# Gated block of short convolution, bidirectional retention and feed-forward network

A Trainium2 kernel in Tile, and a series of changes to it. Each change is traced through the code, then its result is given.

The kernel keeps activations on chip and streams packed weight pieces by DMA into `stage`, from which each half is split into a rounded `hi` and a remainder `lo` tile; `Chunk()` hands the pieces out in `PLAN` order. TensorE forms every large product as three matmuls in `mm3`, accumulating in eight one-bank PSUM tiles, while ScalarE and VectorE evict, apply gates, decay tables and norms. The row scale of the first two RMS norms is not applied to the inputs but folded into evictions through `rtok`, `rrow`, `r2b` and the scaled `rcs`. Retention is computed per head as full 512 by 512 scores times a decay table, then normalized, gated and projected into `yacc`. Tile derives all waits from tile accesses and gives out the slots of the `big`, `t512` and `bank` tags.

## The reference

~~~python
import jax, jax.numpy as jnp
from jax import lax
import numpy as np
D_MODEL = 1024
BATCH = 1
SEQ = 512
DEPTH = 1
CONV_WIDTH = D_MODEL
CONV_K = 3
RET_HEADS = 4
RET_QK_DIM = D_MODEL // RET_HEADS
RET_V_DIM = 2 * RET_QK_DIM
RET_QK = RET_HEADS * RET_QK_DIM
RET_V = RET_HEADS * RET_V_DIM
CHUNK = 128
ROPE_BASE = 10000.0
D_FF = -(-8 * D_MODEL // (3 * 256)) * 256
EPS = 1e-6
IN_SIZES = (CONV_WIDTH, CONV_WIDTH, CONV_WIDTH, RET_QK, RET_QK, RET_V, RET_V, D_MODEL, D_MODEL)
N_IN = sum(IN_SIZES)
kernel_name = "hybrid_shortconv_retention_gated_block"
def rmsnorm(x, g):
    xf = x.astype(jnp.float32)
    y = xf * lax.rsqrt(jnp.mean(xf * xf, axis=-1, keepdims=True) + EPS)
    return (y * g.astype(jnp.float32)).astype(x.dtype)
def rotary(t):
    s, d = t.shape[1], t.shape[-1]
    pos = jnp.arange(s, dtype=jnp.float32)
    freqs = ROPE_BASE ** (-jnp.arange(0, d, 2, dtype=jnp.float32) / d)
    ang = pos[:, None] * freqs[None, :]
    cos = jnp.cos(ang)[None, :, None, :]
    sin = jnp.sin(ang)[None, :, None, :]
    t1, t2 = t[..., : d // 2], t[..., d // 2:]
    return jnp.concatenate([t1 * cos - t2 * sin, t1 * sin + t2 * cos], axis=-1)
def retention_chunkwise(q, k, v, log_gamma, strict):
    b, h, s, dk = q.shape
    dv = v.shape[-1]
    n_chunks = s // CHUNK
    def chunks(t):
        return jnp.moveaxis(t.reshape(b, h, n_chunks, CHUNK, t.shape[-1]), 2, 0)
    idx = jnp.arange(CHUNK, dtype=jnp.float32)
    diff = idx[:, None] - idx[None, :]
    mask = (diff > 0) if strict else (diff >= 0)
    lg = log_gamma[:, None, None]
    intra_decay = jnp.where(mask[None], jnp.exp(jnp.maximum(diff, 0.0)[None] * lg), 0.0)
    xi = jnp.exp((idx + 1.0)[None, :] * log_gamma[:, None])[..., None]
    zeta = jnp.exp((CHUNK - 1.0 - idx)[None, :] * log_gamma[:, None])[..., None]
    chunk_decay = jnp.exp(CHUNK * log_gamma)[:, None, None]
    def step(state, qkv):
        qc, kc, vc = qkv
        scores = jnp.einsum('bhcd,bhmd->bhcm', qc, kc) * intra_decay
        inner = jnp.einsum('bhcm,bhme->bhce', scores, vc)
        cross = jnp.einsum('bhcd,bhde->bhce', qc, state) * xi
        state = chunk_decay * state + jnp.einsum('bhcd,bhce->bhde', kc * zeta, vc)
        return state, inner + cross
    state0 = jnp.zeros((b, h, dk, dv), jnp.float32)
    _, out = lax.scan(step, state0, (chunks(q), chunks(k), chunks(v)))
    return jnp.moveaxis(out, 0, 2).reshape(b, h, s, dv)
def setup_inputs(seed: int = 0) -> dict:
    key = jax.random.key(seed)
    ks = jax.random.split(key, 16)
    f32 = jnp.float32
    def normal(k, shape, scale):
        return jax.random.normal(k, shape, f32) * scale
    def gain(k, shape):
        return 1.0 + 0.05 * jax.random.normal(k, shape, f32)
    base_logit = jnp.log(2.0 ** (5.0 + jnp.arange(RET_HEADS, dtype=f32)) - 1.0)
    return {
        "x": jax.random.normal(ks[0], (BATCH, SEQ, D_MODEL), f32),
        "g_mix": gain(ks[1], (DEPTH, D_MODEL)),
        "w_in": normal(ks[2], (DEPTH, D_MODEL, N_IN), D_MODEL ** -0.5),
        "w_conv": normal(ks[3], (DEPTH, CONV_K, CONV_WIDTH), CONV_K ** -0.5),
        "dec_f": base_logit[None] + 0.01 * jax.random.normal(ks[4], (DEPTH, RET_HEADS), f32),
        "dec_b": base_logit[None] + 0.01 * jax.random.normal(ks[5], (DEPTH, RET_HEADS), f32),
        "g_ret": gain(ks[6], (DEPTH, RET_V)),
        "w_a_out": normal(ks[7], (DEPTH, CONV_WIDTH, D_MODEL), CONV_WIDTH ** -0.5),
        "w_r_out": normal(ks[8], (DEPTH, RET_V, D_MODEL), RET_V ** -0.5),
        "w_o": normal(ks[9], (DEPTH, D_MODEL, D_MODEL), D_MODEL ** -0.5),
        "g_ffn": gain(ks[10], (DEPTH, D_MODEL)),
        "w_ff_gate": normal(ks[11], (DEPTH, D_MODEL, D_FF), D_MODEL ** -0.5),
        "w_ff_up": normal(ks[12], (DEPTH, D_MODEL, D_FF), D_MODEL ** -0.5),
        "w_ff_down": normal(ks[13], (DEPTH, D_FF, D_MODEL), D_FF ** -0.5),
        "g_final": gain(ks[14], (D_MODEL,)),
    }
def reference(x, g_mix, w_in, w_conv, dec_f, dec_b, g_ret, w_a_out, w_r_out, w_o,
              g_ffn, w_ff_gate, w_ff_up, w_ff_down, g_final):
    b, s, _ = x.shape
    dt = x.dtype
    split_points = [int(p) for p in np.cumsum(IN_SIZES)[:-1]]
    for l in range(DEPTH):
        h = rmsnorm(x, g_mix[l])
        proj = h @ w_in[l]
        xc, gb, gc, q, k, v, g_sw, gate_a, gate_r = jnp.split(proj, split_points, axis=-1)
        u = gc * xc
        u_pad = jnp.pad(u, ((0, 0), (CONV_K // 2, CONV_K // 2), (0, 0)))
        conv = u_pad[:, 0:s] * w_conv[l, 0]
        for tap in range(1, CONV_K):
            conv = conv + u_pad[:, tap:tap + s] * w_conv[l, tap]
        y_a = (gb * conv) @ w_a_out[l]
        qf = rotary(q.reshape(b, s, RET_HEADS, RET_QK_DIM).astype(jnp.float32)) * (RET_QK_DIM ** -0.5)
        kf = rotary(k.reshape(b, s, RET_HEADS, RET_QK_DIM).astype(jnp.float32))
        vf = v.reshape(b, s, RET_HEADS, RET_V_DIM).astype(jnp.float32)
        qf, kf, vf = (jnp.transpose(t, (0, 2, 1, 3)) for t in (qf, kf, vf))
        lg_f = jax.nn.log_sigmoid(dec_f[l].astype(jnp.float32))
        lg_b = jax.nn.log_sigmoid(dec_b[l].astype(jnp.float32))
        ret_f = retention_chunkwise(qf, kf, vf, lg_f, strict=False)
        ret_b = jnp.flip(retention_chunkwise(jnp.flip(qf, 2), jnp.flip(kf, 2), jnp.flip(vf, 2),
                                             lg_b, strict=True), 2)
        ret = ret_f + ret_b
        mu = jnp.mean(ret, axis=-1, keepdims=True)
        var = jnp.mean(jnp.square(ret - mu), axis=-1, keepdims=True)
        ret = (ret - mu) * lax.rsqrt(var + EPS)
        ret = jnp.transpose(ret, (0, 2, 1, 3)).reshape(b, s, RET_V) * g_ret[l].astype(jnp.float32)
        y_r = (ret.astype(dt) * jax.nn.silu(g_sw)) @ w_r_out[l]
        merged = jax.nn.sigmoid(gate_a) * y_a + jax.nn.sigmoid(gate_r) * y_r
        x = x + merged @ w_o[l]
        h2 = rmsnorm(x, g_ffn[l])
        x = x + (jax.nn.silu(h2 @ w_ff_gate[l]) * (h2 @ w_ff_up[l])) @ w_ff_down[l]
    return rmsnorm(x, g_final)
_drawn_inputs = setup_inputs
def setup_inputs(seed=0):
    import zlib
    import numpy as np
    out = dict(_drawn_inputs(seed))
    spreads = {}
    factors = {'g_ret': 3.725}
    for name, (base, spread) in spreads.items():
        noise = np.random.default_rng([zlib.crc32(name.encode()), seed]).standard_normal(out[name].shape)
        drawn = base * np.exp(spread * noise) if base else spread * noise
        out[name] = __import__('jax').numpy.asarray(drawn.astype(out[name].dtype))
    for name, factor in factors.items():
        out[name] = (out[name] * factor).astype(out[name].dtype)
    return out
~~~

## The kernel

This version passes the check below.

~~~python
from contextlib import ExitStack
import numpy as np
import concourse.bacc as bacc
import concourse.bass as bass
import concourse.tile as tile
from concourse import mybir
from concourse._compat import with_exitstack
from concourse.bass_utils import run_bass_kernel_spmd
from concourse.masks import make_identity
F32 = mybir.dt.float32
F32R = mybir.dt.float32r
AF = mybir.ActivationFunctionType
ALU = mybir.AluOpType
P = 128
D = 1024
S = 512
KD = D // P
NB = S // P
HEADS = 4
QK = 256
VD = 512
FF = 2816
NFB = FF // P
EPS = 1e-6
C_XC, C_GB, C_GC, C_Q, C_K, C_V, C_G, C_GA, C_GR = (
    0, 1024, 2048, 3072, 4096, 5120, 7168, 9216, 10240)
O_GMIX, O_GFFN, O_GRET, O_CONV, N_COLS = 0, 8, 16, 32, 56
FF_PARTS = ((0, 12), (12, 10))
CH = 2048
WARM = 10
def plan():
    out = []
    def wide(name, c):
        out.append((name, c))
    def a(name, col):
        out.append((name, 0, 8, col, 256))
    def b(name, row, nk, col, nc):
        out.append((name, row, nk, col, nc))
    def v(h):
        for r in (0, 512):
            b("w_in", r, 4, C_V + h * VD, 512)
    def g(h):
        for r in (0, 512):
            b("w_in", r, 4, C_G + h * VD, 512)
    def qk(h):
        a("w_in", C_Q + h * QK)
        a("w_in", C_K + h * QK)
    def wr(h):
        for c in (0, 512):
            b("w_r_out", h * VD, 4, c, 512)
    def mix(s):
        for c in (C_XC, C_GC, C_GB):
            a("w_in", c + s * 256)
    v(0), qk(0), g(0)
    for h in range(HEADS - 1):
        qk(h + 1), v(h + 1), g(h + 1), wr(h)
    mix(0), mix(1), mix(2), wr(3), mix(3)
    for j in range(4):
        a("w_in", C_GR + j * 256)
    for j in range(4):
        a("w_in", C_GA + j * 256)
        a("w_a_out", j * 256)
    for j in range(4):
        a("w_o", j * 256)
    for k0, n in FF_PARTS:
        for j in range(n // 2):
            a("w_ff_gate", (k0 + 2 * j) * P)
            a("w_ff_up", (k0 + 2 * j) * P)
        if n == 12:
            for c in (0, 512):
                for k in range(0, n, 4):
                    b("w_ff_down", (k0 + k) * P, 4, c, 512)
        else:
            for c in (0, 512):
                b("w_ff_down", k0 * P, 4, c, 512)
            b("w_ff_down", (k0 + 4) * P, 2, 0, 1024)
            for c in (0, 512):
                b("w_ff_down", (k0 + 6) * P, 4, c, 512)
    return out
PLAN = plan()
@with_exitstack
def block_kernel(ctx: ExitStack, tc: tile.TileContext, xT, wpack, cols, decs, rot, g_final, out):
    nc = tc.nc
    const = ctx.enter_context(tc.tile_pool(name="const", bufs=1))
    big = ctx.enter_context(tc.tile_pool(name="big", bufs=14))
    stage = ctx.enter_context(tc.tile_pool(name="stage", bufs=2))
    wpool = ctx.enter_context(tc.tile_pool(name="wpool", bufs=5))
    tmp = ctx.enter_context(tc.tile_pool(name="tmp", bufs=6))
    upool = ctx.enter_context(tc.tile_pool(name="upool", bufs=2))
    small = ctx.enter_context(tc.tile_pool(name="small", bufs=4))
    psum = ctx.enter_context(tc.tile_pool(name="psum", bufs=8, space=bass.MemoryType.PSUM))
    def bigtile(dt=F32, n=4):
        return big.tile([P, n, 512], dt, tag="big", name="big", padded_shape=[P, 4, 512])
    def t512(dt=F32):
        return tmp.tile([P, 512], dt, tag="t512", name="t512")
    def bank():
        return psum.tile([P, 512], F32, tag="bank", name="bank")
    def split(src, hi, lo, scale=None):
        if scale is None:
            nc.scalar.copy(hi, src)
            nc.vector.tensor_tensor(out=lo, in0=src, in1=hi.bitcast(F32), op=ALU.subtract)
        else:
            nc.scalar.activation(hi, src, AF.Copy, scale=scale)
            nc.vector.scalar_tensor_tensor(
                out=lo, in0=src, scalar=scale, in1=hi.bitcast(F32),
                op0=ALU.mult, op1=ALU.subtract)
    def transpose(out, src, quarters=range(4)):
        for b in quarters:
            for q in range(4):
                i = src[32 * b:32 * b + 32].rearrange("p j (i q c) -> p j i q c", q=4, c=32)
                o = out[32 * q:32 * q + 32].rearrange("p i (j b c) -> p j i b c", b=4, c=32)
                nc.vector.transpose(o[:, :, :, b, :], i[:, :, :, q, :])
    pos = [0]
    ready = []
    def prefetch(pieces=1, loads=None, splits=None):
        i = pos[0]
        if i >= len(PLAN):
            return
        pos[0] += 1
        st = stage.tile([P, CH], F32, tag="stage", name="stage")
        n = CH // 2
        hs, ls = [], []
        step = CH // pieces
        for c in range(pieces):
            nc.sync.dma_start(st[:, c * step:(c + 1) * step], wpack[i][:, c * step:(c + 1) * step])
            if loads:
                loads(c)
        for half in range(2):
            hi = wpool.tile([P, n], F32R, tag="whi", name="whi")
            lo = wpool.tile([P, n], F32R, tag="wlo", name="wlo")
            hs.append(hi)
            ls.append(lo)
            for c in range(max(1, pieces // 2)):
                m = n // max(1, pieces // 2)
                sl = slice(c * m, (c + 1) * m)
                split(st[:, half * n + c * m:half * n + (c + 1) * m], hi[:, sl], lo[:, sl])
                if splits:
                    splits(half * max(1, pieces // 2) + c)
        ready.append((hs, ls))
    class Chunk:
        def __init__(self):
            if not ready:
                prefetch()
            (self.hs, self.ls) = ready.pop(0)
            _, _, self.nk, _, self.nc = PLAN[pos[0] - len(ready) - 1]
            prefetch()
        def w(self, k, c0, n):
            per = self.nk // 2
            hi, lo = self.hs[k // per], self.ls[k // per]
            o = (k % per) * self.nc + c0
            return hi[:, o:o + n], lo[:, o:o + n]
    def mm3(ps, left, right, first, last):
        (lh, ll), (rh, rl) = left, right
        nc.tensor.matmul(ps, lh, rh, start=first, stop=False)
        nc.tensor.matmul(ps, lh, rl, start=False, stop=False)
        nc.tensor.matmul(ps, ll, rh, start=False, stop=last)
    def act_pair(tiles, k, sl=slice(0, S)):
        hi, lo = tiles
        return hi[k // 4][:, k % 4, sl], lo[k // 4][:, k % 4, sl]
    def feature_major(rhs, evict, block0=0):
        c = Chunk()
        for m in range(2):
            ps = bank()
            for k in range(8):
                mm3(ps, c.w(k, m * P, P), act_pair(rhs, k), k == 0, k == 7)
            evict(block0 + m, ps)
    def token_major(lhs, evict, before=None):
        pss = [bank() for _ in range(NB)]
        for half in range(2):
            c = Chunk()
            for k in range(4):
                kk = half * 4 + k
                if before:
                    before(kk)
                for nb in range(NB):
                    mm3(pss[nb], act_pair(lhs, kk, slice(nb * P, (nb + 1) * P)),
                        c.w(k, 0, 512), kk == 0, kk == 7)
        for nb in range(NB):
            evict(nb, pss[nb])
    ones = const.tile([P, P], F32, name="ones")
    nc.vector.memset(ones, 1.0)
    ones_r = const.tile([P, P], F32R, name="ones_r")
    nc.scalar.copy(ones_r, ones)
    warm = bank()
    for _ in range(WARM):
        nc.tensor.matmul(warm[:, 0:P], ones, ones, start=True, stop=True)
    cols_sb = const.tile([P, N_COLS], F32, name="cols_sb")
    gmix = cols_sb[:, O_GMIX:O_GMIX + 8]
    gffn = cols_sb[:, O_GFFN:O_GFFN + 8]
    gret = cols_sb[:, O_GRET:O_GRET + 16]
    wconv = cols_sb[:, O_CONV:O_CONV + 24]
    xg = ([bigtile(F32R), bigtile(F32R)], [bigtile(F32R), bigtile(F32R)])
    xs = [bigtile(), bigtile()]
    def load_x(k, n=1):
        if k == 0:
            nc.sync.dma_start(cols_sb, cols)
        nc.sync.dma_start(xs[k // 4][:, k % 4:k % 4 + n, :], xT[:, k:k + n, :])
    def split_x(k):
        split(xs[k // 4][:, k % 4, :], xg[0][k // 4][:, k % 4, :], xg[1][k // 4][:, k % 4, :],
              gmix[:, k:k + 1])
    prefetch(4, load_x, split_x)
    for k in (4, 6):
        load_x(k, 2)
    for k in range(4, 8):
        split_x(k)
    rcs = const.tile([P, 2, 512], F32, name="rcs")
    prefetch(2)
    nc.sync.dma_start(rcs, rot)
    ident = const.tile([P, P], F32, name="ident")
    make_identity(nc, ident)
    mhalf = const.tile([P, 8], F32, name="mhalf")
    nc.gpsimd.memset(mhalf, -0.5)
    class SumSq:
        def __init__(self):
            self.acc = None
        def add(self, src):
            sq = t512()
            nc.scalar.activation(sq, src, AF.Square)
            if self.acc is None:
                self.acc = upool.tile([P, 512], F32, tag="sumsq", name="sumsq", bufs=1)
                nc.vector.tensor_copy(self.acc, sq)
            else:
                nc.vector.tensor_tensor(out=self.acc, in0=self.acc, in1=sq, op=ALU.add)
        def split(self):
            self.hi, self.lo = t512(F32R), t512(F32R)
            split(self.acc, self.hi, self.lo)
        def rstd_tokens(self):
            ps = bank()
            for nb in range(NB):
                sl = slice(nb * P, (nb + 1) * P)
                nc.tensor.matmul(ps[:, 2 * nb:2 * nb + 2], self.hi[:, sl], ones_r[:, 0:2], start=True, stop=False)
                nc.tensor.matmul(ps[:, 2 * nb:2 * nb + 2], self.lo[:, sl], ones_r[:, 0:2], start=False, stop=True)
            r = small.tile([P, NB], F32, tag="rtok", name="rtok", bufs=2)
            v = small.tile([P, NB], F32, tag="rtokv", name="rtokv", bufs=2)
            nc.vector.tensor_scalar(
                out=v, in0=ps[:, 0:2 * NB].rearrange("p (n two) -> p n two", two=2)[:, :, 0],
                scalar1=1.0 / D, scalar2=EPS, op0=ALU.mult, op1=ALU.add)
            nc.gpsimd.tensor_tensor(out=r, in0=v, in1=mhalf[:, 0:NB], op=ALU.pow)
            diag = t512()
            for nb in range(NB):
                nc.vector.tensor_scalar_mul(diag[:, nb * P:(nb + 1) * P], ident, r[:, nb:nb + 1])
            self.diag = (t512(F32R), t512(F32R))
            split(diag, *self.diag)
            return r
        def rstd_row(self):
            ps = bank()
            nc.tensor.matmul(ps, ones_r, self.diag[0], start=True, stop=False)
            nc.tensor.matmul(ps, ones_r, self.diag[1], start=False, stop=True)
            return ps
    ss = SumSq()
    for k in range(8):
        ss.add(xs[k // 4][:, k % 4, :])
    ss.split()
    dec = upool.tile([P, 8], F32, tag="sumsq", name="dec", bufs=1, padded_shape=[P, 512])
    nc.sync.dma_start(dec, decs)
    lw = const.tile([P, 6, 8], F32, name="lw")
    nc.vector.tensor_scalar_mul(lw[:, 0], dec, -1.0)
    nc.vector.tensor_tensor(out=lw[:, 0], in0=lw[:, 0], in1=dec, op=ALU.min)
    nc.vector.memset(lw[:, 1], float(np.float32(np.e)))
    nc.gpsimd.tensor_tensor(out=lw[:, 2], in0=lw[:, 1], in1=lw[:, 0], op=ALU.pow)
    nc.vector.tensor_scalar_add(lw[:, 3], lw[:, 2], 2.0)
    nc.vector.reciprocal(lw[:, 3], lw[:, 3])
    nc.vector.tensor_tensor(out=lw[:, 2], in0=lw[:, 2], in1=lw[:, 3], op=ALU.mult)
    nc.vector.tensor_tensor(out=lw[:, 3], in0=lw[:, 2], in1=lw[:, 2], op=ALU.mult)
    nc.vector.tensor_scalar(out=lw[:, 4], in0=lw[:, 3], scalar1=1.0 / 19, scalar2=1.0 / 17,
                            op0=ALU.mult, op1=ALU.add)
    for j in range(15, 0, -2):
        nc.vector.tensor_tensor(out=lw[:, 4], in0=lw[:, 4], in1=lw[:, 3], op=ALU.mult)
        nc.vector.tensor_scalar_add(lw[:, 4], lw[:, 4], 1.0 / j)
    nc.vector.scalar_tensor_tensor(out=lw[:, 4], in0=lw[:, 2], scalar=2.0, in1=lw[:, 4],
                                   op0=ALU.mult, op1=ALU.mult)
    lgam = const.tile([P, 8], F32, name="lgam")
    nc.vector.tensor_scalar_min(lgam, dec, 0.0)
    nc.vector.tensor_tensor(out=lgam, in0=lgam, in1=lw[:, 4], op=ALU.subtract)
    nc.vector.tensor_scalar_mul(lgam[:, 4:8], lgam[:, 4:8], -1.0)
    delta_i = big.tile([P, 896], mybir.dt.int32, tag="big", name="delta_i", padded_shape=[P, 2048])
    nc.gpsimd.iota(delta_i, pattern=[[1, 896]], base=-384, channel_multiplier=-1)
    delta = const.tile([P, 896], F32, name="delta")
    nc.vector.tensor_copy(delta, delta_i)
    def decay(h):
        scr = big.tile([P, 896], F32, tag="big", name="scr", padded_shape=[P, 2048])
        tab = upool.tile([P, 896], F32, tag="decay", name="decay", bufs=1, padded_shape=[P, D])
        nc.vector.tensor_scalar(out=scr, in0=delta, scalar1=0.0, scalar2=lgam[:, 4 + h:5 + h],
                                op0=ALU.min, op1=ALU.mult)
        nc.vector.tensor_scalar(out=tab, in0=delta, scalar1=0.0, scalar2=lgam[:, h:h + 1],
                                op0=ALU.max, op1=ALU.mult)
        nc.vector.tensor_tensor(out=scr, in0=scr, in1=tab, op=ALU.add)
        nc.scalar.activation(tab, scr, AF.Exp)
        return tab
    rtok = [None]
    def do_v():
        vv = (bigtile(F32R), bigtile(F32R))
        def ev(nb, ps):
            split(ps, vv[0][:, nb, :], vv[1][:, nb, :], rtok[0][:, nb:nb + 1])
        return vv, ev
    def do_g():
        sg = bigtile()
        def ev(nb, ps):
            s = t512()
            nc.scalar.activation(s, ps, AF.Sigmoid, scale=rtok[0][:, nb:nb + 1])
            nc.vector.scalar_tensor_tensor(out=sg[:, nb, :], in0=ps, scalar=rtok[0][:, nb:nb + 1],
                                           in1=s, op0=ALU.mult, op1=ALU.mult)
        return sg, ev
    def do_qk(between=None):
        t = (bigtile(F32R), bigtile(F32R))
        for j in range(2):
            pss = {}
            feature_major(xg, lambda m, ps: pss.__setitem__(m, ps))
            if between and j == 0:
                between()
            cos, sin = rcs[:, 0, :], rcs[:, 1, :]
            for i, (c1, c2, op) in enumerate(((cos, sin, ALU.subtract), (sin, cos, ALU.add))):
                a, b = t512(), t512()
                nc.vector.tensor_tensor(out=a, in0=pss[0], in1=c1, op=ALU.mult)
                nc.vector.tensor_tensor(out=b, in0=pss[1], in1=c2, op=ALU.mult)
                nc.vector.tensor_tensor(out=a, in0=a, in1=b, op=op)
                split(a, t[0][:, 2 * j + i, :], t[1][:, 2 * j + i, :])
        return t
    def do_scores(h, qk):
        tab = decay(h)
        p = (bigtile(F32R), bigtile(F32R))
        for mb in range(NB):
            ps = bank()
            for d in range(2):
                sl = slice(mb * P, (mb + 1) * P)
                mm3(ps, (qk[0][:, 2 + d, sl], qk[1][:, 2 + d, sl]), (qk[0][:, d, :], qk[1][:, d, :]),
                    d == 0, d == 1)
            t = t512()
            o = (3 - mb) * P
            nc.vector.scalar_tensor_tensor(out=t, in0=ps, scalar=QK ** -0.5, in1=tab[:, o:o + 512],
                                           op0=ALU.mult, op1=ALU.mult)
            split(t, p[0][:, mb, :], p[1][:, mb, :])
        return p
    def do_pv(p, vv, sg):
        t = bigtile()
        for nb in range(NB):
            ps = bank()
            sl = slice(nb * P, (nb + 1) * P)
            for mb in range(NB):
                mm3(ps, (p[0][:, mb, sl], p[1][:, mb, sl]), (vv[0][:, mb, :], vv[1][:, mb, :]),
                    mb == 0, mb == NB - 1)
            st = small.tile([P, 6], F32, tag="bnst", name="bnst")
            mv = small.tile([P, 4], F32, tag="bnmv", name="bnmv")
            nc.vector.bn_stats(st, ps)
            nc.vector.bn_aggr(mv[:, 0:2], st)
            nc.vector.tensor_scalar_add(mv[:, 2:3], mv[:, 1:2], EPS)
            nc.gpsimd.tensor_tensor(out=mv[:, 3:4], in0=mv[:, 2:3], in1=mhalf[:, 0:1], op=ALU.pow)
            nc.vector.tensor_scalar(out=t[:, nb, :], in0=ps, scalar1=mv[:, 0:1], scalar2=mv[:, 3:4],
                                    op0=ALU.subtract, op1=ALU.mult)
            nc.vector.tensor_tensor(out=t[:, nb, :], in0=t[:, nb, :], in1=sg[:, nb, :], op=ALU.mult)
        return t
    def do_t(h, t):
        tt = bigtile()
        transpose(tt, t)
        yr = (bigtile(F32R), bigtile(F32R))
        for eb in range(4):
            split(tt[:, eb, :], yr[0][:, eb, :], yr[1][:, eb, :], gret[:, 4 * h + eb:4 * h + eb + 1])
        return yr
    yacc = [bigtile(), bigtile()]
    def do_wr(h, yr):
        for half in range(2):
            c = Chunk()
            for m in range(4):
                ps = bank()
                for k in range(4):
                    mm3(ps, c.w(k, m * P, P), (yr[0][:, k, :], yr[1][:, k, :]), k == 0, k == 3)
                dst = yacc[half][:, m, :]
                if h == 0:
                    nc.scalar.copy(dst, ps)
                else:
                    nc.vector.tensor_tensor(out=dst, in0=ps, in1=dst, op=ALU.add)
    z = ([None, None], [None, None])
    r2b = const.tile([P, 512], F32, name="r2b")
    rrow = const.tile([P, 512], F32, name="rrow")
    def do_mix(s):
        if s % 2 == 0:
            for i in range(2):
                z[i][s // 2] = bigtile(F32R)
        us = []
        def ev_x(m, ps):
            a = t512()
            nc.vector.tensor_tensor(out=a, in0=ps, in1=r2b, op=ALU.mult)
            us.append(a)
        feature_major(xg, ev_x)
        cv = []
        def ev_c(m, ps):
            b = 2 * s + m
            u = upool.tile([P, 514], F32, tag="u", name="u")
            nc.vector.memset(u[:, 0:1], 0.0)
            nc.vector.memset(u[:, 513:514], 0.0)
            nc.vector.tensor_tensor(out=u[:, 1:513], in0=ps, in1=us[m], op=ALU.mult)
            c = t512()
            nc.scalar.activation(c, u[:, 0:512], AF.Copy, scale=wconv[:, 3 * b:3 * b + 1])
            for tap in (1, 2):
                nc.vector.scalar_tensor_tensor(
                    out=c, in0=u[:, tap:tap + 512], scalar=wconv[:, 3 * b + tap:3 * b + tap + 1],
                    in1=c, op0=ALU.mult, op1=ALU.add)
            nc.vector.tensor_tensor(out=c, in0=c, in1=rrow, op=ALU.mult)
            cv.append(c)
        feature_major(xg, ev_c)
        def ev_b(m, ps):
            b = 2 * s + m
            c = cv[m]
            nc.vector.tensor_tensor(out=c, in0=ps, in1=c, op=ALU.mult)
            split(c, z[0][b // 4][:, b % 4, :], z[1][b // 4][:, b % 4, :])
        feature_major(xg, ev_b)
    vv, ev = do_v()
    def before_v(kk):
        if kk == 7:
            rtok[0] = ss.rstd_tokens()
    token_major(xg, ev, before_v)
    def row_x():
        nc.scalar.copy(rrow, ss.rstd_row())
        for i in range(2):
            nc.vector.tensor_tensor(out=rcs[:, i, :], in0=rcs[:, i, :], in1=rrow, op=ALU.mult)
        nc.vector.tensor_tensor(out=r2b, in0=rrow, in1=rrow, op=ALU.mult)
    qk = do_qk(row_x)
    sg, ev = do_g()
    token_major(xg, ev)
    for h in range(HEADS):
        p = do_scores(h, qk)
        if h < HEADS - 1:
            qk = do_qk()
            t = do_pv(p, vv, sg)
            vv, ev = do_v()
            token_major(xg, ev)
            yr = do_t(h, t)
            sg, ev = do_g()
            token_major(xg, ev)
            do_wr(h, yr)
        else:
            do_mix(0)
            t = do_pv(p, vv, sg)
            yr = do_t(h, t)
            do_mix(1)
            do_mix(2)
            do_wr(h, yr)
            do_mix(3)
    def ev_gr(b, ps):
        a = t512()
        nc.vector.tensor_tensor(out=a, in0=ps, in1=rrow, op=ALU.mult)
        nc.scalar.activation(a, a, AF.Sigmoid)
        y = yacc[b // 4][:, b % 4, :]
        nc.vector.tensor_tensor(out=y, in0=y, in1=a, op=ALU.mult)
    for j in range(4):
        feature_major(xg, ev_gr, 2 * j)
    mt = ([bigtile(F32R), bigtile(F32R)], [bigtile(F32R), bigtile(F32R)])
    for j in range(4):
        sa = []
        def ev_ga(b, ps):
            a = t512()
            nc.vector.tensor_tensor(out=a, in0=ps, in1=rrow, op=ALU.mult)
            nc.scalar.activation(a, a, AF.Sigmoid)
            sa.append(a)
        feature_major(xg, ev_ga, 2 * j)
        def ev_ya(b, ps):
            a = sa[b % 2]
            nc.vector.tensor_tensor(out=a, in0=ps, in1=a, op=ALU.mult)
            nc.vector.tensor_tensor(out=a, in0=a, in1=yacc[b // 4][:, b % 4, :], op=ALU.add)
            split(a, mt[0][b // 4][:, b % 4, :], mt[1][b // 4][:, b % 4, :])
        feature_major(z, ev_ya, 2 * j)
    xs = [bigtile(), bigtile()]
    for k in range(2):
        nc.sync.dma_start(xs[k], xT[:, 4 * k:4 * k + 4, :])
    x1g = ([bigtile(F32R), bigtile(F32R)], [bigtile(F32R), bigtile(F32R)])
    ss = SumSq()
    def ev_o(b, ps):
        x1 = xs[b // 4][:, b % 4, :]
        nc.vector.tensor_tensor(out=x1, in0=ps, in1=x1, op=ALU.add)
        split(x1, x1g[0][b // 4][:, b % 4, :], x1g[1][b // 4][:, b % 4, :], gffn[:, b:b + 1])
        ss.add(x1)
    for j in range(4):
        feature_major(mt, ev_o, 2 * j)
    ss.split()
    act = [None] * 6
    def ev_gate(b, ps, box):
        a, s = t512(), t512()
        nc.vector.tensor_tensor(out=a, in0=ps, in1=rrow, op=ALU.mult)
        nc.scalar.activation(s, a, AF.Sigmoid)
        nc.vector.tensor_tensor(out=a, in0=a, in1=s, op=ALU.mult)
        nc.vector.tensor_tensor(out=a, in0=a, in1=rrow, op=ALU.mult)
        box.append(a)
    def ev_up(b, ps, box):
        a = box[b % 2]
        nc.vector.tensor_tensor(out=a, in0=ps, in1=a, op=ALU.mult)
        split(a, act[b // 4][:, b % 4, :], act[3 + b // 4][:, b % 4, :])
    def pair(j):
        if j % 2 == 0:
            act[j // 2], act[3 + j // 2] = bigtile(F32R), bigtile(F32R)
        box = []
        feature_major(x1g, lambda b, ps: ev_gate(b, ps, box), 2 * j)
        feature_major(x1g, lambda b, ps: ev_up(b, ps, box), 2 * j)
    def pair_first():
        act[0], act[3] = bigtile(F32R), bigtile(F32R)
        gp, box = [], []
        feature_major(x1g, lambda b, ps: gp.append((b, ps)), 0)
        ss.rstd_tokens()
        up = []
        feature_major(x1g, lambda b, ps: up.append((b, ps)), 0)
        nc.scalar.copy(rrow, ss.rstd_row())
        for b, ps in gp:
            ev_gate(b, ps, box)
        for b, ps in up:
            ev_up(b, ps, box)
    y = [bigtile(), bigtile()]
    def down_mm(c, k, c0, nb, ps, kk, last, first=0, cn=512):
        hi, lo = act[kk // 4], act[3 + kk // 4]
        sl = slice(nb * P, (nb + 1) * P)
        mm3(ps, (hi[:, kk % 4, sl], lo[:, kk % 4, sl]), c.w(k, c0, cn), kk == first, kk == last)
    pair_first()
    for j in range(1, 6):
        pair(j)
        if j < 5:
            for q in (2 * (j % 2), 2 * (j % 2) + 1):
                transpose(y[(j - 1) // 2], xs[(j - 1) // 2], (q,))
    for half in range(2):
        pss = [bank() for _ in range(NB)]
        for kc in range(3):
            c = Chunk()
            for k in range(4):
                for nb in range(NB):
                    down_mm(c, k, 0, nb, pss[nb], 4 * kc + k, 11)
        for nb in range(NB):
            nc.vector.tensor_tensor(out=y[half][:, nb, :], in0=pss[nb], in1=y[half][:, nb, :], op=ALU.add)
    for j in range(5):
        pair(j)
    gf = upool.tile([P, D], F32, tag="decay", name="gf", bufs=1)
    nc.sync.dma_start(gf, g_final)
    pss = [[bank() for _ in range(NB)] for _ in range(2)]
    for half in range(2):
        c = Chunk()
        for k in range(4):
            for nb in range(NB):
                down_mm(c, k, 0, nb, pss[half][nb], k, 9)
    c = Chunk()
    for k in range(2):
        for half in range(2):
            for nb in range(NB):
                down_mm(c, k, half * 512, nb, pss[half][nb], 4 + k, 5 if half and nb == NB - 1 else 9)
    yt = y[1][:, NB - 1, :]
    nc.vector.tensor_tensor(out=yt, in0=pss[1][NB - 1], in1=yt, op=ALU.add)
    cs = [Chunk(), Chunk()]
    for nb in range(NB):
        ac = small.tile([P, 6], F32, tag="fin", name="fin")
        yf = [t512(), t512()]
        cuts = (0, 512, 1024) if nb < NB - 1 else (0, 512, 768, 1024)
        for i, (c0, c1) in enumerate(zip(cuts, cuts[1:])):
            half, o = c0 // 512, c0 % 512
            n = c1 - c0
            fresh = half == 1 and nb == NB - 1
            ps = bank()[:, 0:n] if fresh else pss[half][nb]
            for k in range(4):
                down_mm(cs[half], k, o, nb, ps, 6 + k, 9, 6 if fresh else 0, n)
            yt = y[half][:, nb, o:o + n]
            yg = yf[half][:, o:o + n]
            nc.vector.tensor_tensor(out=yt, in0=ps, in1=yt, op=ALU.add)
            sq = t512()
            nc.scalar.activation(sq[:, 0:n], yt, AF.Square, accum_out=ac[:, i:i + 1])
            if i < len(cuts) - 2:
                if i == 0:
                    nc.vector.tensor_scalar(out=ac[:, 3:4], in0=ac[:, 0:1], scalar1=1.0 / D, scalar2=EPS,
                                            op0=ALU.mult, op1=ALU.add)
                else:
                    nc.vector.scalar_tensor_tensor(out=ac[:, 3:4], in0=ac[:, i:i + 1], scalar=1.0 / D,
                                                   in1=ac[:, 3:4], op0=ALU.mult, op1=ALU.add)
            nc.vector.tensor_tensor(out=yg, in0=yt, in1=gf[:, c0:c1], op=ALU.mult)
        i = len(cuts) - 2
        nc.vector.scalar_tensor_tensor(out=ac[:, 4:5], in0=ac[:, i:i + 1], scalar=1.0 / D,
                                       in1=ac[:, 3:4], op0=ALU.mult, op1=ALU.add)
        nc.gpsimd.tensor_tensor(out=ac[:, 5:6], in0=ac[:, 4:5], in1=mhalf[:, 0:1], op=ALU.pow)
        nc.scalar.activation(yf[0], yf[0], AF.Copy, scale=ac[:, 5:6])
        nc.vector.tensor_scalar_mul(yf[1], yf[1], ac[:, 5:6])
        for half in (1, 0):
            nc.sync.dma_start(out[nb * P:(nb + 1) * P, half * 512:(half + 1) * 512], yf[half])
def pack_weights(arrays):
    out = np.empty((len(PLAN), P, CH), np.float32)
    for i, (name, row, nk, col, ncol) in enumerate(PLAN):
        blk = arrays[name][row:row + nk * P, col:col + ncol]
        out[i] = blk.reshape(nk, P, ncol).transpose(1, 0, 2).reshape(P, CH)
    return out
def rotation():
    pos = np.arange(S, dtype=np.float32)
    e = -np.arange(0, QK, 2, dtype=np.float32) / np.float32(QK)
    freqs = np.power(np.float64(10000.0), e.astype(np.float64)).astype(np.float32)
    ang = (freqs[:, None] * pos[None, :]).astype(np.float64)
    return np.stack([np.cos(ang), np.sin(ang)], axis=1).astype(np.float32)
def by_partition(v, n):
    return v.reshape(n, P).T
def kernel(**inputs):
    a = {k: np.asarray(v) for k, v in inputs.items()}
    w = {k: a[k][0] for k in ("w_in", "w_a_out", "w_r_out", "w_o", "w_ff_gate", "w_ff_up", "w_ff_down")}
    cols = np.concatenate([
        by_partition(a["g_mix"][0], 8), by_partition(a["g_ffn"][0], 8), by_partition(a["g_ret"][0], 16),
        a["w_conv"][0].reshape(3, 8, P).transpose(2, 1, 0).reshape(P, 24),
    ], axis=1)
    decs = np.broadcast_to(np.concatenate([a["dec_f"][0], a["dec_b"][0]])[None], (P, 8))
    arrays = {
        "xT": np.ascontiguousarray(a["x"][0].T.reshape(KD, P, S).transpose(1, 0, 2)),
        "wpack": pack_weights(w),
        "cols": np.ascontiguousarray(cols),
        "decs": np.ascontiguousarray(decs),
        "rot": rotation(),
        "g_final": np.ascontiguousarray(np.broadcast_to(a["g_final"][None], (P, D))),
    }
    nc = bacc.Bacc("TRN2", target_bir_lowering=False, num_devices=1)
    args = [nc.dram_tensor(n, v.shape, F32, kind="ExternalInput").ap() for n, v in arrays.items()]
    args.append(nc.dram_tensor("y", (S, D), F32, kind="ExternalOutput").ap())
    with tile.TileContext(nc) as tc:
        block_kernel(tc, *args)
    r = run_bass_kernel_spmd(nc, [arrays], core_ids=[0])
    return r.results[0]["y"].reshape(1, S, D)
~~~

## The check

Each version is built for the chip and then run in the instruction-level simulator with its race detector on. The run must end, and the outputs must be finite and agree with the reference within bounds. A version can fail by a data race (a PSUM bank conflict among them), a semaphore race, a deadlock, NaN or inf, wrong values, a read of memory that it has not written, or a refusal by the build. The simulator fills memory that was never written with NaN and refuses most reads of bytes that still belong to an earlier tile. Tile gives a tile its slot at its first write; tiles of one tag take their slots in the order in which the code first writes them, while other ready work may be reordered; a deadlock over slots is found when the kernel is built.

## Change 1, to the kernel above

~~~diff
--- before.py
+++ after.py
@@ -177,39 +177,29 @@
                         c.w(k, 0, 512), kk == 0, kk == 7)
         for nb in range(NB):
             evict(nb, pss[nb])
-    ones = const.tile([P, P], F32, name="ones")
-    nc.vector.memset(ones, 1.0)
-    ones_r = const.tile([P, P], F32R, name="ones_r")
-    nc.scalar.copy(ones_r, ones)
-    warm = bank()
-    for _ in range(WARM):
-        nc.tensor.matmul(warm[:, 0:P], ones, ones, start=True, stop=True)
     cols_sb = const.tile([P, N_COLS], F32, name="cols_sb")
+    nc.scalar.dma_start(cols_sb, cols)
     gmix = cols_sb[:, O_GMIX:O_GMIX + 8]
     gffn = cols_sb[:, O_GFFN:O_GFFN + 8]
     gret = cols_sb[:, O_GRET:O_GRET + 16]
     wconv = cols_sb[:, O_CONV:O_CONV + 24]
     xg = ([bigtile(F32R), bigtile(F32R)], [bigtile(F32R), bigtile(F32R)])
     xs = [bigtile(), bigtile()]
-    def load_x(k, n=1):
+    for k in range(0, 8, 2):
+        nc.scalar.dma_start(xs[k // 4][:, k % 4:k % 4 + 2, :], xT[:, k:k + 2, :])
         if k == 0:
-            nc.sync.dma_start(cols_sb, cols)
-        nc.sync.dma_start(xs[k // 4][:, k % 4:k % 4 + n, :], xT[:, k:k + n, :])
-    def split_x(k):
-        split(xs[k // 4][:, k % 4, :], xg[0][k // 4][:, k % 4, :], xg[1][k // 4][:, k % 4, :],
-              gmix[:, k:k + 1])
-    prefetch(4, load_x, split_x)
-    for k in (4, 6):
-        load_x(k, 2)
-    for k in range(4, 8):
-        split_x(k)
-    rcs = const.tile([P, 2, 512], F32, name="rcs")
+            prefetch(4)
     prefetch(2)
-    nc.sync.dma_start(rcs, rot)
     ident = const.tile([P, P], F32, name="ident")
     make_identity(nc, ident)
+    ones = const.tile([P, P], F32, name="ones")
+    nc.vector.memset(ones, 1.0)
+    ones_r = const.tile([P, 2], F32R, name="ones_r")
+    nc.vector.tensor_copy(ones_r, ones[:, 0:2])
     mhalf = const.tile([P, 8], F32, name="mhalf")
     nc.gpsimd.memset(mhalf, -0.5)
+    rcs = const.tile([P, 2, 512], F32, name="rcs")
+    nc.scalar.dma_start(rcs, rot)
     class SumSq:
         def __init__(self):
             self.acc = None
@@ -228,8 +218,8 @@
             ps = bank()
             for nb in range(NB):
                 sl = slice(nb * P, (nb + 1) * P)
-                nc.tensor.matmul(ps[:, 2 * nb:2 * nb + 2], self.hi[:, sl], ones_r[:, 0:2], start=True, stop=False)
-                nc.tensor.matmul(ps[:, 2 * nb:2 * nb + 2], self.lo[:, sl], ones_r[:, 0:2], start=False, stop=True)
+                nc.tensor.matmul(ps[:, 2 * nb:2 * nb + 2], self.hi[:, sl], ones_r, start=True, stop=False)
+                nc.tensor.matmul(ps[:, 2 * nb:2 * nb + 2], self.lo[:, sl], ones_r, start=False, stop=True)
             r = small.tile([P, NB], F32, tag="rtok", name="rtok", bufs=2)
             v = small.tile([P, NB], F32, tag="rtokv", name="rtokv", bufs=2)
             nc.vector.tensor_scalar(
~~~

The change drops the warm-up matmuls and the `split_x` calls, loads `x`, `cols` and `rot` through `nc.scalar.dma_start`, and makes `ones_r` a `[P, 2]` tile. Two things are to be checked: whether every part of the `xg` tiles is written before `token_major` and `feature_major` read it, and whether the `ones_r` operand in `rstd_row` has the shape that its output `ps` needs.

The kernel's only writer of the four `xg` tiles is `split_x`. The diff removes its definition and its eight calls, and the new loop fills `xs` and, through `prefetch(4)`, weight tiles. `token_major(xg, ev, before_v)` thus issues matmuls on tiles that no line writes. This is a fault of contents and slots, and Tile assigns slots only while the `TileContext` exits, after all of `block_kernel` has been traced.

`ones_r` is now `[P, 2]`. In `rstd_tokens` it is the moving operand: `self.hi[:, sl]` has 128 columns, so the product is 128 by 2 and fits `ps[:, 2 * nb:2 * nb + 2]`. `rstd_row` still issues `nc.tensor.matmul(ps, ones_r, self.diag[0], start=True, stop=False)`, with `ones_r` stationary. The Trainium skill, page "TensorE: Matmul & The Clock Gate", states that a matmul computes `lhsT.T @ rhs`, so this product has 2 partitions, while `ps` is a whole `bank()` of 128.

The shapes are compared when `row_x` traces this matmul from inside `do_qk`. That precedes the context's exit, so the build stops here before the unwritten `xg` is met.

Verdict: the build refuses it.

Result: the version was refused by the build.

~~~text
AssertionError: matmul output partition dimension mismatch: expected 2 (lhsT free dimension), but got 128
  line 407, in block_kernel: qk = do_qk(row_x)
  line 300, in do_qk: between()
  line 403, in row_x: nc.scalar.copy(rrow, ss.rstd_row())
  line 237, in rstd_row: nc.tensor.matmul(ps, ones_r, self.diag[0], start=True, stop=False)
~~~

## Change 2, to the kernel above

~~~diff
--- before.py
+++ after.py
@@ -552,7 +552,6 @@
             for k in range(4):
                 down_mm(cs[half], k, o, nb, ps, 6 + k, 9, 6 if fresh else 0, n)
             yt = y[half][:, nb, o:o + n]
-            yg = yf[half][:, o:o + n]
             nc.vector.tensor_tensor(out=yt, in0=ps, in1=yt, op=ALU.add)
             sq = t512()
             nc.scalar.activation(sq[:, 0:n], yt, AF.Square, accum_out=ac[:, i:i + 1])
@@ -563,15 +562,15 @@
                 else:
                     nc.vector.scalar_tensor_tensor(out=ac[:, 3:4], in0=ac[:, i:i + 1], scalar=1.0 / D,
                                                    in1=ac[:, 3:4], op0=ALU.mult, op1=ALU.add)
-            nc.vector.tensor_tensor(out=yg, in0=yt, in1=gf[:, c0:c1], op=ALU.mult)
+            nc.vector.tensor_tensor(out=yt, in0=yt, in1=gf[:, c0:c1], op=ALU.mult)
         i = len(cuts) - 2
         nc.vector.scalar_tensor_tensor(out=ac[:, 4:5], in0=ac[:, i:i + 1], scalar=1.0 / D,
                                        in1=ac[:, 3:4], op0=ALU.mult, op1=ALU.add)
         nc.gpsimd.tensor_tensor(out=ac[:, 5:6], in0=ac[:, 4:5], in1=mhalf[:, 0:1], op=ALU.pow)
-        nc.scalar.activation(yf[0], yf[0], AF.Copy, scale=ac[:, 5:6])
-        nc.vector.tensor_scalar_mul(yf[1], yf[1], ac[:, 5:6])
+        nc.scalar.activation(y[0][:, nb, :], y[0][:, nb, :], AF.Copy, scale=ac[:, 5:6])
+        nc.vector.tensor_scalar_mul(y[1][:, nb, :], y[1][:, nb, :], ac[:, 5:6])
         for half in (1, 0):
-            nc.sync.dma_start(out[nb * P:(nb + 1) * P, half * 512:(half + 1) * 512], yf[half])
+            nc.sync.dma_start(out[nb * P:(nb + 1) * P, half * 512:(half + 1) * 512], y[half][:, nb, :])
 def pack_weights(arrays):
     out = np.empty((len(PLAN), P, CH), np.float32)
     for i, (name, row, nk, col, ncol) in enumerate(PLAN):
~~~

The change applies the final gain and the row scale in place in `y`, and sends `y[half][:, nb, :]` to `out` instead of the `yf` tiles. Two things are to be checked: whether the `Square` activation reads each `yt` before the product with `gf` overwrites it, and whether the `yf` tiles, still requested but not written, leave the `t512` slots free for `sq`.

For each cut, VectorE adds `ps` into `yt`, ScalarE runs `Square` on `yt` into `sq[:, 0:n]` with its sum in `ac[:, i:i + 1]`, and VectorE then writes `yt` times `gf[:, c0:c1]` back over `yt`. The last two run on different engines but touch the same bytes of `y`, so Tile records the write after the read and makes the product wait. The sum is of ungained values. Both scalings follow the products on the same bytes, read and write identical addresses, and precede the DMA that reads `y[half][:, nb, :]`. Different `nb` use disjoint columns.

`yf = [t512(), t512()]` still requests eight tiles over four trips, but none is written, and a slot is given at the first write. They occupy nothing. The only `t512` tiles written in this loop are nine `sq` tiles, two for each of three trips and three for the last. Each has one accessor and is free when its activation ends, so six slots rotate without a circle. No `bigtile` is first written after this loop starts, so holding `y` until the DMA blocks no tile.

Verdict: it passes the check.

Result: the version passed the check.

## Change 3, on top of change 2

This one passes the check and is taken as given; a later change starts from it.

~~~diff
--- before.py
+++ after.py
@@ -27,7 +27,7 @@
 O_GMIX, O_GFFN, O_GRET, O_CONV, N_COLS = 0, 8, 16, 32, 56
 FF_PARTS = ((0, 12), (12, 10))
 CH = 2048
-WARM = 10
+WARM = 8
 def plan():
     out = []
     def wide(name, c):
@@ -53,8 +53,8 @@
             a("w_in", c + s * 256)
     v(0), qk(0), g(0)
     for h in range(HEADS - 1):
-        qk(h + 1), v(h + 1), g(h + 1), wr(h)
-    mix(0), mix(1), mix(2), wr(3), mix(3)
+        qk(h + 1), v(h + 1), wr(h), g(h + 1)
+    mix(0), mix(1), wr(3), mix(2), mix(3)
     for j in range(4):
         a("w_in", C_GR + j * 256)
     for j in range(4):
@@ -104,12 +104,6 @@
             nc.vector.scalar_tensor_tensor(
                 out=lo, in0=src, scalar=scale, in1=hi.bitcast(F32),
                 op0=ALU.mult, op1=ALU.subtract)
-    def transpose(out, src, quarters=range(4)):
-        for b in quarters:
-            for q in range(4):
-                i = src[32 * b:32 * b + 32].rearrange("p j (i q c) -> p j i q c", q=4, c=32)
-                o = out[32 * q:32 * q + 32].rearrange("p i (j b c) -> p j i b c", b=4, c=32)
-                nc.vector.transpose(o[:, :, :, b, :], i[:, :, :, q, :])
     pos = [0]
     ready = []
     def prefetch(pieces=1, loads=None, splits=None):
@@ -179,8 +173,8 @@
             evict(nb, pss[nb])
     ones = const.tile([P, P], F32, name="ones")
     nc.vector.memset(ones, 1.0)
-    ones_r = const.tile([P, P], F32R, name="ones_r")
-    nc.scalar.copy(ones_r, ones)
+    ones_r = const.tile([P, 2], F32R, name="ones_r")
+    nc.scalar.copy(ones_r, ones[:, 0:2])
     warm = bank()
     for _ in range(WARM):
         nc.tensor.matmul(warm[:, 0:P], ones, ones, start=True, stop=True)
@@ -228,24 +222,21 @@
             ps = bank()
             for nb in range(NB):
                 sl = slice(nb * P, (nb + 1) * P)
-                nc.tensor.matmul(ps[:, 2 * nb:2 * nb + 2], self.hi[:, sl], ones_r[:, 0:2], start=True, stop=False)
-                nc.tensor.matmul(ps[:, 2 * nb:2 * nb + 2], self.lo[:, sl], ones_r[:, 0:2], start=False, stop=True)
+                nc.tensor.matmul(ps[:, 2 * nb:2 * nb + 2], self.hi[:, sl], ones_r, start=True, stop=False)
+                nc.tensor.matmul(ps[:, 2 * nb:2 * nb + 2], self.lo[:, sl], ones_r, start=False, stop=True)
             r = small.tile([P, NB], F32, tag="rtok", name="rtok", bufs=2)
             v = small.tile([P, NB], F32, tag="rtokv", name="rtokv", bufs=2)
             nc.vector.tensor_scalar(
                 out=v, in0=ps[:, 0:2 * NB].rearrange("p (n two) -> p n two", two=2)[:, :, 0],
                 scalar1=1.0 / D, scalar2=EPS, op0=ALU.mult, op1=ALU.add)
             nc.gpsimd.tensor_tensor(out=r, in0=v, in1=mhalf[:, 0:NB], op=ALU.pow)
-            diag = t512()
+            self.diag = t512()
             for nb in range(NB):
-                nc.vector.tensor_scalar_mul(diag[:, nb * P:(nb + 1) * P], ident, r[:, nb:nb + 1])
-            self.diag = (t512(F32R), t512(F32R))
-            split(diag, *self.diag)
+                nc.vector.tensor_scalar_mul(self.diag[:, nb * P:(nb + 1) * P], ident, r[:, nb:nb + 1])
             return r
         def rstd_row(self):
             ps = bank()
-            nc.tensor.matmul(ps, ones_r, self.diag[0], start=True, stop=False)
-            nc.tensor.matmul(ps, ones_r, self.diag[1], start=False, stop=True)
+            nc.tensor.matmul(ps, ones, self.diag, start=True, stop=True)
             return ps
     ss = SumSq()
     for k in range(8):
@@ -350,11 +341,13 @@
             nc.vector.tensor_tensor(out=t[:, nb, :], in0=t[:, nb, :], in1=sg[:, nb, :], op=ALU.mult)
         return t
     def do_t(h, t):
-        tt = bigtile()
-        transpose(tt, t)
         yr = (bigtile(F32R), bigtile(F32R))
         for eb in range(4):
-            split(tt[:, eb, :], yr[0][:, eb, :], yr[1][:, eb, :], gret[:, 4 * h + eb:4 * h + eb + 1])
+            ps = bank()
+            for nb in range(NB):
+                nc.tensor.transpose(ps[:, nb * P:(nb + 1) * P], t[:, nb, eb * P:(eb + 1) * P], ident)
+            g = gret[:, 4 * h + eb:4 * h + eb + 1]
+            split(ps, yr[0][:, eb, :], yr[1][:, eb, :], g)
         return yr
     yacc = [bigtile(), bigtile()]
     def do_wr(h, yr):
@@ -372,7 +365,7 @@
     z = ([None, None], [None, None])
     r2b = const.tile([P, 512], F32, name="r2b")
     rrow = const.tile([P, 512], F32, name="rrow")
-    def do_mix(s):
+    def do_mix(s, between=None):
         if s % 2 == 0:
             for i in range(2):
                 z[i][s // 2] = bigtile(F32R)
@@ -382,6 +375,8 @@
             nc.vector.tensor_tensor(out=a, in0=ps, in1=r2b, op=ALU.mult)
             us.append(a)
         feature_major(xg, ev_x)
+        if between:
+            between()
         cv = []
         def ev_c(m, ps):
             b = 2 * s + m
@@ -425,16 +420,16 @@
             vv, ev = do_v()
             token_major(xg, ev)
             yr = do_t(h, t)
+            do_wr(h, yr)
             sg, ev = do_g()
             token_major(xg, ev)
-            do_wr(h, yr)
         else:
             do_mix(0)
             t = do_pv(p, vv, sg)
-            yr = do_t(h, t)
-            do_mix(1)
+            box = []
+            do_mix(1, lambda: box.append(do_t(h, t)))
+            do_wr(h, box[0])
             do_mix(2)
-            do_wr(h, yr)
             do_mix(3)
     def ev_gr(b, ps):
         a = t512()
@@ -503,16 +498,22 @@
         for b, ps in up:
             ev_up(b, ps, box)
     y = [bigtile(), bigtile()]
+    def residual():
+        for half in range(2):
+            for nb in range(NB):
+                ps = bank()
+                for j in range(4):
+                    nc.tensor.transpose(ps[:, j * P:(j + 1) * P], xs[half][:, j, nb * P:(nb + 1) * P], ident)
+                nc.scalar.copy(y[half][:, nb, :], ps)
     def down_mm(c, k, c0, nb, ps, kk, last, first=0, cn=512):
         hi, lo = act[kk // 4], act[3 + kk // 4]
         sl = slice(nb * P, (nb + 1) * P)
         mm3(ps, (hi[:, kk % 4, sl], lo[:, kk % 4, sl]), c.w(k, c0, cn), kk == first, kk == last)
     pair_first()
-    for j in range(1, 6):
+    pair(1)
+    residual()
+    for j in range(2, 6):
         pair(j)
-        if j < 5:
-            for q in (2 * (j % 2), 2 * (j % 2) + 1):
-                transpose(y[(j - 1) // 2], xs[(j - 1) // 2], (q,))
     for half in range(2):
         pss = [bank() for _ in range(NB)]
         for kc in range(3):
@@ -542,7 +543,6 @@
     cs = [Chunk(), Chunk()]
     for nb in range(NB):
         ac = small.tile([P, 6], F32, tag="fin", name="fin")
-        yf = [t512(), t512()]
         cuts = (0, 512, 1024) if nb < NB - 1 else (0, 512, 768, 1024)
         for i, (c0, c1) in enumerate(zip(cuts, cuts[1:])):
             half, o = c0 // 512, c0 % 512
~~~

## Change 4, on top of change 3

~~~diff
--- before.py
+++ after.py
@@ -297,8 +297,6 @@
         for j in range(2):
             pss = {}
             feature_major(xg, lambda m, ps: pss.__setitem__(m, ps))
-            if between and j == 0:
-                between()
             cos, sin = rcs[:, 0, :], rcs[:, 1, :]
             for i, (c1, c2, op) in enumerate(((cos, sin, ALU.subtract), (sin, cos, ALU.add))):
                 a, b = t512(), t512()
@@ -400,16 +398,17 @@
             split(c, z[0][b // 4][:, b % 4, :], z[1][b // 4][:, b % 4, :])
         feature_major(xg, ev_b)
     vv, ev = do_v()
-    def before_v(kk):
-        if kk == 7:
-            rtok[0] = ss.rstd_tokens()
-    token_major(xg, ev, before_v)
-    def row_x():
-        nc.scalar.copy(rrow, ss.rstd_row())
-        for i in range(2):
-            nc.vector.tensor_tensor(out=rcs[:, i, :], in0=rcs[:, i, :], in1=rrow, op=ALU.mult)
-        nc.vector.tensor_tensor(out=r2b, in0=rrow, in1=rrow, op=ALU.mult)
-    qk = do_qk(row_x)
+    pend = []
+    token_major(xg, lambda nb, ps: pend.append((nb, ps)))
+    rtok[0] = ss.rstd_tokens()
+    for nb, ps in pend:
+        ev(nb, ps)
+    ps = ss.rstd_row()
+    nc.scalar.copy(rrow, ps)
+    nc.vector.tensor_tensor(out=r2b, in0=rrow, in1=rrow, op=ALU.mult)
+    nc.vector.tensor_tensor(out=rcs[:, 0, :], in0=rcs[:, 0, :], in1=rrow, op=ALU.mult)
+    nc.vector.tensor_tensor(out=rcs[:, 1, :], in0=rcs[:, 1, :], in1=rrow, op=ALU.mult)
+    qk = do_qk()
     sg, ev = do_g()
     token_major(xg, ev)
     for h in range(HEADS):
~~~

The change holds the evictions of the first `token_major` in `pend`, runs `rstd_tokens` after its matmuls, and computes `rrow`, `r2b` and the scaled `rcs` before `do_qk`. Two things are to be checked: whether the banks held in `pend` leave slots for those of `rstd_tokens` and `rstd_row`, and whether `rtok[0]` and the scaled `rcs` are written before `ev` and `do_qk` read them.

Up to `do_qk()`, the code writes these `bank` tiles: `warm`, the four of the first `token_major`, one in `rstd_tokens` and one in `rstd_row`. That is seven against `bufs=8`, so each gets its slot even if none has been released. The splits that release the four held banks need `rtok[0]`, whose own bank is the sixth, and the two `vv` tiles, which with `xg`, `xs` and `delta_i` make nine `big` tiles of fourteen. Their groups are closed, since `kk == 7` sets `stop` on the last matmul of each.

`ev` reads `rtok[0][:, nb:nb + 1]` only when it is called, and `rtok[0] = ss.rstd_tokens()` stands before the loop over `pend`. Tile sees the power operation write that tile and the splits read it, and orders them.

`rstd_row` reads the `self.diag` that `rstd_tokens` has written, `nc.scalar.copy(rrow, ps)` follows, and the two products into `rcs[:, 0, :]` and `rcs[:, 1, :]` read `rrow`. `do_qk()` takes `cos` and `sin` from `rcs` after them in code order, so its reads depend on the scaled values. No chunk moves, so `PLAN` still matches.

Verdict: it passes the check.

Result: the version passed the check.

## Change 5, to the kernel above

~~~diff
--- before.py
+++ after.py
@@ -372,7 +372,7 @@
     z = ([None, None], [None, None])
     r2b = const.tile([P, 512], F32, name="r2b")
     rrow = const.tile([P, 512], F32, name="rrow")
-    def do_mix(s):
+    def do_mix(s, between=None):
         if s % 2 == 0:
             for i in range(2):
                 z[i][s // 2] = bigtile(F32R)
@@ -382,6 +382,8 @@
             nc.vector.tensor_tensor(out=a, in0=ps, in1=r2b, op=ALU.mult)
             us.append(a)
         feature_major(xg, ev_x)
+        if between:
+            between()
         cv = []
         def ev_c(m, ps):
             b = 2 * s + m
@@ -405,16 +407,17 @@
             split(c, z[0][b // 4][:, b % 4, :], z[1][b // 4][:, b % 4, :])
         feature_major(xg, ev_b)
     vv, ev = do_v()
-    def before_v(kk):
-        if kk == 7:
-            rtok[0] = ss.rstd_tokens()
-    token_major(xg, ev, before_v)
-    def row_x():
-        nc.scalar.copy(rrow, ss.rstd_row())
-        for i in range(2):
-            nc.vector.tensor_tensor(out=rcs[:, i, :], in0=rcs[:, i, :], in1=rrow, op=ALU.mult)
-        nc.vector.tensor_tensor(out=r2b, in0=rrow, in1=rrow, op=ALU.mult)
-    qk = do_qk(row_x)
+    pend = []
+    token_major(xg, lambda nb, ps: pend.append((nb, ps)))
+    rtok[0] = ss.rstd_tokens()
+    for nb, ps in pend:
+        ev(nb, ps)
+    ps = ss.rstd_row()
+    nc.scalar.copy(rrow, ps)
+    nc.vector.tensor_tensor(out=r2b, in0=rrow, in1=rrow, op=ALU.mult)
+    nc.vector.tensor_tensor(out=rcs[:, 0, :], in0=rcs[:, 0, :], in1=rrow, op=ALU.mult)
+    nc.vector.tensor_tensor(out=rcs[:, 1, :], in0=rcs[:, 1, :], in1=rrow, op=ALU.mult)
+    qk = do_qk()
     sg, ev = do_g()
     token_major(xg, ev)
     for h in range(HEADS):
~~~

The change collects the first `token_major` banks in `pend`, evicts them after `rstd_tokens`, prepares `rrow`, `r2b` and `rcs` ahead of `do_qk`, and gives `do_mix` an optional `between`. Two things are to be checked: whether the `t512` slots suffice for `self.hi`, `self.lo`, `diag` and the `self.diag` pair, and whether the `bank` slots suffice while `pend` holds four.

`ss.split()` writes two `t512` tiles, `self.hi` and `self.lo`. `rstd_tokens` then writes `diag` and the two tiles of `self.diag`. That makes five against `bufs=6`. The eight `sq` tiles come earlier, and each is free once its copy or add into `self.acc` has read it. Between `ss.split()` and `rstd_row` nothing else writes a `t512` tile: the matmuls of `token_major` use banks, and `ev` of `do_v` splits straight into `vv`. The first `a, b` of `do_qk` come after `rstd_row`, by which point the readers of all five have been issued, so these slots can be released without any later tile.

The `bank` tiles written up to there are `warm`, four in `pend`, one in `rstd_tokens` and one in `rstd_row`: seven against `bufs=8`. Even with none released, no write waits for a slot.

`rtok[0]` is assigned before the loop that calls `ev`, and `rcs` is multiplied by `rrow` before `do_qk()` reads it. No caller passes `between` to `do_mix`, so `if between:` is never taken.

Verdict: it passes the check.

Result: the version passed the check.
